# A change to a kernel

A Trainium2 kernel in raw Bass. Each change is traced through the code before it is run; then its result is given, and at the end why.

## The inputs

From the reference program:

~~~python
D_MODEL = 1024
BATCH = 1
SEQ = 1024
DEPTH = 1
DEC_BATCH = 8
DEC_SEQ = 8
PAST_LEN = 8192
PAGE_SIZE = 128
W_LRU = D_MODEL
LRU_BLOCKS = 8
LRU_BW = W_LRU // LRU_BLOCKS
CONV_W = 4
RG_C = 8.0
GLA_HEADS = 4
GLA_DK = (D_MODEL // 2) // GLA_HEADS
GLA_DV = D_MODEL // GLA_HEADS
GATE_RANK = 16
GATE_NORM = 16.0
CHUNK = 64
IN_SIZES = [W_LRU, W_LRU, GLA_HEADS * GLA_DK, GLA_HEADS * GLA_DK,
            GLA_HEADS * GLA_DV, GLA_HEADS * GLA_DV, GATE_RANK, 2 * D_MODEL]
N_IN = sum(IN_SIZES)
IN_SPLITS = [int(s) for s in np.cumsum(IN_SIZES)[:-1]]
EPS = 1e-6
kernel_name = "hawk_gla_parallel_gated_step"
_drawn_inputs = setup_inputs
def setup_inputs(seed: int = 0) -> dict:
    key = jax.random.key(seed)
    ks = jax.random.split(key, 24)
    nrm = lambda k_, shape, s: jax.random.normal(k_, shape, jnp.float32) * s
    u = jax.random.uniform(ks[9], (DEPTH, W_LRU), jnp.float32, 0.9, 0.999)
    s = u ** (1.0 / RG_C)
    lam = jnp.log(s) - jnp.log1p(-s)
    return {
        "x_prompt": nrm(ks[0], (BATCH, SEQ, D_MODEL), 1.0),
        "x_sample": nrm(ks[1], (DEC_BATCH, DEC_SEQ, D_MODEL), 1.0),
        "state_lru_h": nrm(ks[2], (DEPTH, DEC_BATCH, W_LRU), 0.5),
        "state_lru_conv": nrm(ks[3], (DEPTH, DEC_BATCH, CONV_W - 1, W_LRU), 1.0),
        "state_gla": nrm(ks[4], (DEPTH, DEC_BATCH, GLA_HEADS, GLA_DK, GLA_DV), 0.5),
        "norm_g": 1.0 + nrm(ks[5], (DEPTH, D_MODEL), 0.01),
        "w_in": nrm(ks[6], (DEPTH, D_MODEL, N_IN), D_MODEL ** -0.5),
        "conv_w": nrm(ks[7], (DEPTH, CONV_W, W_LRU), CONV_W ** -0.5),
        "conv_b": nrm(ks[8], (DEPTH, W_LRU), 0.01),
        "w_r": nrm(ks[10], (DEPTH, LRU_BLOCKS, LRU_BW, LRU_BW), LRU_BW ** -0.5),
        "b_r": nrm(ks[11], (DEPTH, W_LRU), 0.01),
        "w_i": nrm(ks[12], (DEPTH, LRU_BLOCKS, LRU_BW, LRU_BW), LRU_BW ** -0.5),
        "b_i": nrm(ks[13], (DEPTH, W_LRU), 0.01),
        "lam": lam,
        "w_a2": nrm(ks[14], (DEPTH, GATE_RANK, GLA_HEADS * GLA_DK), GATE_RANK ** -0.5),
        "b_a": nrm(ks[15], (DEPTH, GLA_HEADS * GLA_DK), 0.01),
        "gla_norm_g": 1.0 + nrm(ks[16], (DEPTH, GLA_HEADS * GLA_DV), 0.01),
        "w_lru_o": nrm(ks[17], (DEPTH, W_LRU, D_MODEL), W_LRU ** -0.5),
        "w_gla_o": nrm(ks[18], (DEPTH, GLA_HEADS * GLA_DV, D_MODEL), (GLA_HEADS * GLA_DV) ** -0.5),
        "b_merge": nrm(ks[19], (DEPTH, 2 * D_MODEL), 0.01),
        "w_out": nrm(ks[20], (DEPTH, D_MODEL, D_MODEL), D_MODEL ** -0.5),
        "final_norm_g": 1.0 + nrm(ks[21], (D_MODEL,), 0.01),
    }
def setup_inputs(seed=0):
    import zlib
    import numpy as np
    out = dict(_drawn_inputs(seed))
    spreads = {}
    factors = {'norm_g': 3.746,
     'b_r': 38.698,
     'b_i': 26.418,
     'b_a': 24.294,
     'gla_norm_g': 46.607,
     'b_merge': 28.717,
     'final_norm_g': 30.141,
     'conv_b': 3.263}
    for name, (base, spread) in spreads.items():
        noise = np.random.default_rng([zlib.crc32(name.encode()), seed]).standard_normal(out[name].shape)
        drawn = base * np.exp(spread * noise) if base else spread * noise
        out[name] = __import__('jax').numpy.asarray(drawn.astype(out[name].dtype))
    for name, factor in factors.items():
        out[name] = (out[name] * factor).astype(out[name].dtype)
    return out
~~~

## The kernel

This version passes the check below. Parts that the changes do not touch are left out, as marked.

~~~python
import concourse.bass as bass
from concourse import mybir
from contextlib import ExitStack
F32 = mybir.dt.float32
F32R = mybir.dt.float32r
BF16 = mybir.dt.bfloat16
U32 = mybir.dt.uint32
U16 = mybir.dt.uint16
ALU = mybir.AluOpType
ACT = mybir.ActivationFunctionType
P = 128
D = 1024
KT = D // P
# ... lines 14 to 17 left out
PIECE = 364
PIECES = 3
TOK = PIECE * PIECES
# ... lines 21 to 45 left out
N_LRU, N_MIXA, N_GLA = 0, 2 * KT, 4 * KT
N_GB = N_GLA + 6 * HEADS
N_YB = N_GB + 8
ONE = 1
STARTS_AT_ONE = ("wa2_lo", "ma_ok", "wo_lo", "r_tanh", "i_tanh", "zg_silu", "x_tail", "i_done", "z_silu", "hz_ok",
# ... lines 51 to 66 left out
def build(nc, t, out):
    ctx = ExitStack()
    with ctx:
        base = -(-nc.sbuf_base // 32) * 32
        def at(name, shape, dt, offset):
            return nc.alloc_sbuf_tensor_at(name, shape, dt, offset=base + offset)
        TILE = TOK * 4
        SLOT = -(-TILE // 32) * 32
        o_xn = 0
        o_raw = o_xn + 2 * KT * TILE
# ... lines 77 to 79 left out
        o_const = o_keep + KT * TILE
        xn = at("xn", [P, 2, KT, TOK], F32R, o_xn)
        raw = at("raw", [P, 2, KT, P], F32, o_raw)
        whi = at("whi", [P, 2, KT, P], F32R, o_hi)
        wlo = at("wlo", [P, 2, KT, P], F32R, o_lo)
        keep = at("keep", [P, KT, TOK], F32, o_keep)
        a = [o_const]
        def take(name, shape, dt, size):
            h = at(name, shape, dt, a[0])
# ... lines 89 to 98 left out
        notfirst = take("notfirst", [P, TOK], BF16, TOK * 2)
# ... lines 100 to 103 left out
        wa2 = take("wa2", [3 * A2, P], F32R, P * 4)
        o_alo = a[0]
        alo = take("alo", [3 * A2, TOK], F32R, TILE)
        tails = at("tails", [P, KT, NTAIL], F32, o_alo)
        o_last = o_alo + -(-(PIECES - 1) * PIECE * 4 // 32) * 32
        aw = at("aw", [P, KT, A2], F32R, o_last)
        araw = at("araw", [P, KT, RANK], F32, o_alo + KT * NTAIL * 4)
        assert KT * NTAIL * 4 + KT * RANK * 4 <= o_last - o_alo and o_last + KT * A2 * 4 <= o_alo + TILE
        o_work = a[0]
        w = [o_work]
        def work(name, shape, dt, size):
# ... lines 115 to 120 stand in the diff
        xcs = work("xcs", [P, 2, TOK], F32R, 2 * TILE)
        tr = work("tr", [P, TOK], F32, TILE)
        ti = work("ti", [P, TOK], F32, TILE)
        dec = work("dec", [P, TOK], F32, TILE)
        wt = work("wt", [P, TOK], F32, TILE)
        tz = work("tz", [P, TOK], F32, TILE)
        sz = work("sz", [P, TOK], F32, TILE)
        hh = work("hh", [P, TOK], F32, TILE)
        fix = work("fix", [P, NSEQ], F32, NSEQ * 4)
        graw = work("graw", [P, 2, P], F32, 2 * P * 4)
        ghi = work("ghi", [P, 2, P], F32R, 2 * P * 4)
        glo = work("glo", [P, 2, P], F32R, 2 * P * 4)
        xt = at("xt", [P, TTILES, D], F32, o_work)
# ... lines 134 to 140 stand in the diff
        kb = work("kb", [P, TOK], F32, TILE)
        gb = work("gb", [P, TOK], F32, TILE)
        skey = at("skey", [P, P], F32R, w[0])
        svhi = at("svhi", [P, DV], F32R, w[0] + P * 4)
        svlo = at("svlo", [P, DV], F32R, w[0] + (P + DV) * 4)
        dd = work("dd", [P, TOK], F32, TILE)
        sqs = at("sqs", [P, 2, TOK], F32R, w[0])
        qk = work("qk", [P, 2, TOK], F32, 2 * TILE)
        qks = work("qks", [P, len(SLEVELS), STOK], F32, len(SLEVELS) * STOK * 4)
        vT = work("vT", [P, TOK], F32, TILE)
        vv = work("vv", [P, TTILES, DV], F32, TTILES * DV * 4)
        att = work("att", [P, TTILES, P], F32, TTILES * P * 4)
        skeys = at("skeys", [P, NSEQ, P], F32R, w[0])
        kt = work("kt", [P, TOK], F32, TILE)
# ... lines 155 to 158 left out
        assert w[0] <= nc.sbuf_usable_end - base and o_work + 2 * KT * TILE <= nc.sbuf_usable_end - base
        assert NTAIL * KT * 4 <= TILE
# ... lines 161 to 163 left out
        wos = at("wos", [P, 2, KT, D], F32R, o_xn)
        woraw = at("woraw", [P, D], F32, o_xn + 2 * KT * D * 4)
        mal = at("mal", [P, 2, NTOK], F32, o_glaconst)
        assert o_glaconst + 2 * NTOK * 4 <= o_work
        w[0] = o_work
# ... lines 169 to 174 left out
        ps = ctx.enter_context(nc.psum_tensor("ps", [P, 8, 512], F32))
        bankA, bankB = 0, 3
        bankX, bankR = (slice(6, 8), slice(4, 6)), 2
        def columns(j):
            return slice(j * PIECE, min((j + 1) * PIECE, NTOK))
        def part_of(b, j):
            return ps[:, b + j, 0:columns(j).stop - columns(j).start]
        def slot3(b):
            return ps[:, b:b + PIECES, 0:PIECE]
        def p3(ap):
            return ap.rearrange("p (a b) -> p a b", a=PIECES)
        scratch = nc.dram_tensor("branch_a", (KT, P, TOK), F32, kind="Internal").ap()
        def sem(name):
            return ctx.enter_context(nc.semaphore(name))
        s = {n: sem(n) for n in (
# ... lines 190 to 196 stand in the diff
            "dve_passed", "pe_passed", "sp_passed", "act_passed",
            "alo_in", "alo_hi", "alo_lo", "alo_mm", "alo_first", "alo_ok", "wa2_in", "wa2_hi", "wa2_lo", "att_zero", "c_full", "c_act", "c_dve",
            "g_abs", "g_exp", "g_ln", "g_ok", "b_ok", "q_ok", "k_ok", "lev_d", "lev_e", "lev_qk", "vT_ok",
            "kt_d", "kt_e", "kt_ok", "qb_e", "qb_ok", "dlast_ok", "st_ok", "ktm_ok", "att_step", "st0_in", "st_out", "st0_out",
            "smp_hi", "smp_lo", "smask_ok", "o_sq", "sq_sum", "sq_hi", "sq_lo", "n_rstd", "zg_tanh", "zg_silu", "o_norm", "og0_ok", "og1_ok",
            "gb_tanh0", "gb_tanh1", "wo_in", "wo_hi", "wo_lo", "mal_in0", "mal_in1", "yb_part", "merged0", "merged1",
            "fng_in", "m_hi", "m_lo", "y_mm", "y_res", "y_sq", "y_rms", "y_rstd", "y_ok", "y_out0", "y_out1",
            "ylo_ok", "ylo_add", "yh_mm", "yh_res", "yh_sq", "yh_sum", "yh_rms",
        )}
        s_x = [sem(f"x_in{n}") for n in range(4)]
# ... lines 207 to 215 left out
        assert NSTEP % 2 == 0
# ... lines 217 to 221 left out
        def drained_at(h, n):
            if n < 0:
                assert STEPS[-1][1] == STEPS[n][1]
# ... lines 225 to 252 left out
        def _(sp):
# ... lines 254 to 276 left out
            def load(n, slot, src):
                sp.wait_ge(s["lo_ok"], n - 1)
                sp.sem_inc(s["sp_passed"], 1)
                sp.dma_start(raw[:, slot], src).then_inc(s_raw[slot], 16)
            def load_gates(i):
                sp.dma_start(graw[:, 0], t["w_r"][0][i]).then_inc(s["g_in"], 16)
                sp.dma_start(graw[:, 1], t["w_i"][0][i]).then_inc(s["g_in"], 16)
# ... lines 284 to 286 left out
            with sp.Fori(1, KT) as i:
                load(2 * i, 0, w_in[:, :, bass.ds(i * P + COL_X, P)])
                load(2 * i + 1, 1, w_in[:, :, bass.ds(i * P + COL_Z, P)])
                sp.wait_ge(s["g_lo"], i)
                load_gates(i)
            for i in range(2):
                load(N_MIXA + i, i, w_in[:, :, COL_GA + i * P:COL_GA + (i + 1) * P])
            with sp.Fori(0, KT - 2) as i:
                load(2 * i + N_MIXA + 2, 0, w_in[:, :, bass.ds(i * P + (COL_GA + 2 * P), P)])
                load(2 * i + N_MIXA + 3, 1, w_lo_v[:, :, bass.ds(i * P, P)])
            for i in range(KT - 2, KT):
                load(N_MIXA + KT + i, i % 2, w_lo_v[:, :, i * P:(i + 1) * P])
            with sp.Fori(0, HEADS) as h:
# ... lines 300 to 306 left out
            with sp.Fori(0, KT // 2) as i:
# ... lines 308 to 310 left out
            with sp.Fori(0, KT // 2) as i:
                for j in range(2):
                    load(2 * i + (N_YB + j), (N_YB + j) % 2, w_go_v[:, :, bass.ds(i * 2 * P + j * P, P)])
                    sp.wait_ge(s["job_done"], N_YB)
# ... lines 315 to 318 left out
            sp.wait_ge(s["job_done"], N_YB + KT)
# ... lines 320 to 332 left out
        def _(pool):
# ... lines 334 to 341 left out
            pool.affine_select(out=ident[:, :], in_=ident[:, :], compare_op=ALU.not_equal, fill=1.0, base=0,
                               pattern=[[-1, P]], channel_multiplier=1).then_inc(s["ident_ok"], 1)
            def lo(i, c):
                pool.wait_ge(s["hi_ok"], 2 * i + (c + 1))
                pool.tensor_tensor(wlo[:, c % 2], raw[:, c % 2], whi[:, c % 2].bitcast(F32), ALU.subtract).then_inc(s["lo_ok"], 1)
            def level_masks(levels):
                for l in levels:
                    m = LEVELS[l]
                    for w in range(2):
                        mask = lmask[:, l, w, :]
                        step(pool.memset(mask, 1.0))
                        step(pool.affine_select(out=mask, in_=mask, compare_op=ALU.is_ge, fill=0.0, base=-w * m,
                                                pattern=[[-2 * m, 64 // m], [0, m]], channel_multiplier=1))
                        step(pool.affine_select(out=mask, in_=mask, compare_op=ALU.is_ge, fill=0.0, base=(w + 1) * m - 1,
# ... lines 356 to 362 left out
            step(pool.affine_select(out=smask[0:STOK, :], in_=smask[0:STOK, :], compare_op=ALU.is_ge, fill=0.0, base=0,
                                    pattern=[[-SLEN, NSEQ]], channel_multiplier=1))
            step(pool.affine_select(out=smask[0:STOK, :], in_=smask[0:STOK, :], compare_op=ALU.is_ge, fill=0.0, base=SLEN - 1,
# ... lines 366 to 370 left out
            pool.memset(notfirst[:, NTOK:TOK], 0.0).then_inc(s["masks_ok"], 1)
            lo(1, 1)
            with pool.Fori(2, (N_YB + KT) // 2) as i:
# ... lines 374 to 376 left out
        def _(pe):
            def split_product(dst, wh, wl, mh, ml, first, last):
                pe.matmul(dst, wh, mh, start=first, stop=False)
                pe.matmul(dst, wh, ml, start=False, stop=False)
                return pe.matmul(dst, wl, mh, start=False, stop=last)
            def piece(c, b, mov, j, ks=range(KT)):
                for k in ks:
                    cols = columns(j)
                    ins = split_product(part_of(b, j), whi[:, c % 2, k, :], wlo[:, c % 2, k, :],
                                        mov[:, 0, k, cols], mov[:, 1, k, cols], k == 0, k == KT - 1)
                return ins
            def job(i, c, b, mov):
                pe.wait_ge(s["lo_ok"], 2 * i + (c + 1))
                for j in range(PIECES):
                    ins = piece(c, b, mov, j)
                ins.then_inc(s["job_done"], 1)
# ... lines 393 to 416 left out
            pe.wait_ge(s["lo_ok"], 1)
            piece(0, bankA, xn, 0, FIRST)
            x_transpose(4)
            piece(0, bankA, xn, 0, SECOND)
            x_transpose(5)
            pe.wait_ge(s["lo_ok"], 2)
            piece(1, bankB, xn, 0, FIRST)
            x_transpose(6)
            piece(1, bankB, xn, 0, SECOND)
            x_transpose(7)
            pe.wait_ge(s["x_lo"], 6)
            piece(0, bankA, xn, 1, FIRST)
            x_transpose(8)
            piece(0, bankA, xn, 1, SECOND)
            pe.wait_ge(s["x_lo"], TTILES - 1)
            piece(1, bankB, xn, 1)
# ... lines 433 to 435 left out
            piece(0, bankA, xn, 2).then_inc(s["job_done"], 1)
            piece(1, bankB, xn, 2).then_inc(s["job_done"], 1)
            def gate_pair(i, evacuated, gates):
                pe.wait_ge(s["xc_lo"], i + 1)
                pe.wait_ge(s["g_lo"], i + 1)
                for g in gates:
                    b = (bankA, bankB)[g]
                    if g == 0:
                        pe.wait_ge(s["x_evac"], evacuated)
                        pe.wait_ge(s["r_tanh"], i + ONE)
                    else:
                        pe.wait_ge(s["z_silu"], i + (ONE + 1))
                    for j in range(PIECES):
                        cols = columns(j)
                        ins = split_product(part_of(b, j), ghi[:, g, :], glo[:, g, :], xcs[:, 0, cols], xcs[:, 1, cols],
                                            True, True)
                    ins.then_inc(s["r_done"] if g == 0 else s["i_done"], 1)
            with pe.Fori(0, KT - 1) as i:
                pe.wait_ge(s["x_evac"], i + 1)
                pe.wait_ge(s["r_tanh"], i + ONE)
# ... lines 456 to 462 stand in the diff
            pe.wait_ge(s["i_tanh"], KT + ONE)
            job(0, N_MIXA + 1, bankB, xn)
            pe.wait_ge(s["ga_done"], 1)
            job(0, N_MIXA + 2, bankA, xn)
            pe.wait_ge(s["ga_done"], 2)
            with pe.Fori(0, KT - 3) as i:
                pe.wait_ge(s["ma_ok"], i + ONE)
                pe.wait_ge(s["lo_ok"], 2 * i + (N_MIXA + 4))
                for k in range(KT):
                    pe.wait_ge(s["act_lo"], k + 1)
                    piece(N_MIXA + 3, bankB, act_s, 0, range(k, k + 1))
                piece(N_MIXA + 3, bankB, act_s, 1)
                piece(N_MIXA + 3, bankB, act_s, 2).then_inc(s["job_done"], 1)
                pe.wait_ge(s["ga_done"], i + 3)
                job(i, N_MIXA + 4, bankA, xn)
            pe.wait_ge(s["ma_ok"], KT - 3 + ONE)
            job(0, N_MIXA + 2 * KT - 3, bankB, act_s)
            pe.wait_ge(s["ga_done"], KT)
            job(0, N_MIXA + 2 * KT - 2, bankA, act_s)
            pe.wait_ge(s["ma_ok"], KT - 2 + ONE)
            job(0, N_MIXA + 2 * KT - 1, bankB, act_s)
            pe.wait_ge(s["h_tail"], KT)
# ... lines 485 to 489 left out
            for j in range(PIECES):
                for k in range(KT):
                    for r in range(2):
                        ins = pe.matmul(ps[0:2 * RANK, bankA + j, 0:PIECE], aw[:, k, :], xn[:, r, k, j * PIECE:(j + 1) * PIECE],
# ... lines 494 to 497 left out
            pe.wait_ge(s["lo_ok"], N_GLA + 1)
            piece(N_GLA, bankA, xn, 0)
            piece(N_GLA, bankA, xn, 1)
            pe.wait_ge(s["alo_ok"], PIECES)
            piece(N_GLA, bankA, xn, 2).then_inc(s["job_done"], 1)
            pe.wait_ge(s["tails_ok"], 2)
            pe.wait_ge(s["ma_ok"], KT + ONE)
            with pe.Fori(0, HEADS) as h:
# ... lines 506 to 508 left out
                def gate(j):
                    def emit(b):
                        return pe.matmul(ps[:, b, 0:PIECE], wa2[:, :], alo[:, j * PIECE:(j + 1) * PIECE], start=True, stop=True)
# ... lines 512 to 564 left out
                def part(c, b, j, ks=range(KT)):
                    ins = piece(N_GLA + c, b, xn, j, ks)
                    if j == PIECES - 1 and ks[-1] == KT - 1:
                        ins.then_inc(s["job_done"], 1)
# ... lines 569 to 596 left out
                def start_job(c):
                    pe.wait_ge(s["lo_ok"], 6 * h + (N_GLA + c + 1))
# ... lines 599 to 691 left out
            pe.wait_ge(s["act_lo"], 2 * KT)
            with pe.Fori(0, KT // 2) as i:
                for j, b in ((0, bankA), (1, bankB)):
                    pe.wait_ge(gb_tanh[j], KT // 2 + ONE)
                    pe.wait_ge(merged[j], i + ONE)
                    job(i, N_YB + j, b, act_s)
# ... lines 698 to 726 left out
            with pe.Fori(1, NCHUNK // 2) as i:
# ... lines 728 to 735 left out
        def _(act):
            def hi(i, c):
                act.wait_ge(s_raw[c % 2], 16 * i + 16 * (c // 2 + 1))
                if not isinstance(i, int) or c >= 2:
                    act.wait_ge(s["job_done"], 2 * i + (c - 1))
                act.activation(whi[:, c % 2], raw[:, c % 2], ACT.Copy).then_inc(s["hi_ok"], 1)
# ... lines 742 to 744 left out
            def x_rms(n):
# ... lines 746 to 750 left out
                act.activation(rstd[0:nr, n:n + 1], ssum[0:nr, n:n + 1], ACT.Sqrt, scale=1.0 / D, bias=ssum[0:nr, 31:32]).then_inc(s["x_rms"], 1)
            def x_hi(n):
                nr = x_rows[n][2]
                act.wait_ge(s["x_T"], n + 1)
                act.activation(xn[:, 0, :, n * P:n * P + nr].rearrange("p (a c) n -> p a c n", a=2),
                               ps[:, bankX[n % 2], :].rearrange("p a (c n) -> p a c n", n=P)[:, :, :, 0:nr],
                               ACT.Copy).then_inc(s["x_hi"], 1)
            x_rms(0)
            x_rms(1)
            for n in range(TTILES):
# ... lines 761 to 763 left out
                if n == 1:
                    hi(0, 0)
                if n == 3:
                    hi(0, 1)
# ... lines 768 to 770 left out
            act.activation(tiny[:, 0, :], tiny[:, 0, :], ACT.Exp, scale=-1.0).then_inc(s["tiny_ok"], 1)
            act.wait_ge(s["x_T"], TTILES)
            act.wait_ge(s["x_lo"], TTILES)
            def evacuate_x(i):
                act.wait_ge(s["x_tail"], i + ONE)
                act.activation(xbuf[:, HIST:HIST + 2 * PIECE].rearrange("p (a b) -> p a b", a=2), ps[:, bankA:bankA + 2, 0:PIECE], ACT.Copy)
                act.activation(xbuf[:, HIST + 2 * PIECE:XS], ps[:, bankA + 2, 0:SEQ - 2 * PIECE], ACT.Copy)
                act.activation(xbuf[:, XS:XW].rearrange("p (q n) -> p q n", q=NSEQ)[:, :, HIST:HIST + SLEN],
                               ps[:, bankA + 2, SEQ - 2 * PIECE:NTOK - 2 * PIECE].rearrange("p (q n) -> p q n", q=NSEQ),
                               ACT.Copy).then_inc(s["x_evac"], 1)
            def gate_hi(i):
                act.wait_ge(s["g_in"], 32 * (i + 1))
                act.activation(ghi[:, :, :], graw[:, :, :], ACT.Copy).then_inc(s["g_hi"], 1)
            def conv_hi(i):
                act.wait_ge(s["conv_step"], 8 * (i + 1))
                act.activation(xcs[:, 0, :], xc[:, :], ACT.Copy).then_inc(s["xc_hi"], 1)
            def z_tanh(i):
                act.wait_ge(s["job_done"], 2 * i + 2)
                act.wait_ge(s["z_silu"], i + ONE)
                act.activation(p3(tz[:, :]), slot3(bankB), ACT.Tanh, scale=0.5).then_inc(s["z_tanh"], 1)
            def i_gate_tanh(i, dst):
                act.wait_ge(s["dvec_ok"], 1)
                act.wait_ge(s["i_done"], i + (ONE + 1))
                if dst is ti:
                    act.wait_ge(s["hz_ok"], i + ONE)
                act.activation(p3(dst[:, :]), slot3(bankB), ACT.Tanh, scale=0.5, bias=dvec[:, i, V_BI:V_BI + 1]).then_inc(s["i_tanh"], 1)
            def r_gate_tanh(i):
                act.wait_ge(s["r_done"], i + 1)
                act.activation(p3(tr[:, :]), slot3(bankA), ACT.Tanh, scale=0.5, bias=dvec[:, i, V_BR:V_BR + 1]).then_inc(s["r_tanh"], 1)
            def decay(i, dst):
                act.wait_ge(s["r_tanh"], i + (ONE + 1))
                act.activation(dst[:, :], tr[:, :], ACT.Exp, scale=dvec[:, i, V_NC:V_NC + 1], bias=dvec[:, i, V_NC:V_NC + 1]).then_inc(s["a_ok"], 1)
                if dst is not dec:
                    act.wait_ge(s["u_ok"], i)
                act.activation(wt[:, :], tr[:, :], ACT.Tanh, scale=dvec[:, i, V_C:V_C + 1], bias=dvec[:, i, V_C:V_C + 1]).then_inc(s["t_ok"], 1)
            def decay_root(i):
                act.wait_ge(s["w_ok"], i + 1)
                act.activation(wt[:, :], wt[:, :], ACT.Sqrt, scale=0.25).then_inc(s["m_ok"], 1)
            hi(0, 2)
            evacuate_x(0)
            gate_hi(0)
            z_tanh(0)
            hi(0, 3)
            conv_hi(0)
            def act_step(i):
                act.wait_ge(s["job_done"], 2 * i + 3)
                evacuate_x(i + 1)
                i_gate_tanh(i, ti)
                r_gate_tanh(i)
                hi(i, 4)
                gate_hi(i + 1)
                decay(i, dec)
                conv_hi(i + 1)
            with act.Fori(0, KT - 2) as i:
                act_step(i)
                decay_root(i)
# ... lines 827 to 833 stand in the diff
            i_gate_tanh(KT - 1, late[:, 0, :])
            decay(KT - 1, late[:, 1, :])
# ... lines 836 to 844 stand in the diff
                act.activation(p3(keep[:, i, :]), slot3(b), ACT.Tanh, scale=0.5, bias=dvec[:, i, V_BMA:V_BMA + 1]).then_inc(s["ga_done"], 1)
# ... lines 846 to 857 stand in the diff
            gate_a(2, bankA, N_MIXA + 3)
            hi(0, N_MIXA + 4)
            act.wait_ge(s["act_lo"], KT)
            with act.Fori(0, KT - 3) as i:
                hi(i, N_MIXA + 5)
                store_a(i)
                gate_a(i + 3, bankA, 2 * i + (N_MIXA + 5))
                hi(i, N_MIXA + 6)
            hi(0, N_MIXA + 2 * KT - 1)
            store_a(KT - 3)
            hi(0, N_MIXA + 2 * KT)
            store_a(KT - 2)
            hi(0, N_MIXA + 2 * KT + 1)
            store_a(KT - 1)
            act.wait_ge(s["tails_T"], 1)
            for j in range(PIECES):
                act.wait_ge(s["alo_mm"], j + 1)
                for r in (0, 2):
                    ins = act.activation(alo[r * A2:(r + 1) * A2, j * PIECE:(j + 1) * PIECE], ps[0:A2, bankA + j, 0:PIECE], ACT.Copy)
                ins.then_inc(s["alo_first"], 1)
            act.wait_ge(s["ma_out"], 16 * KT)
            for n in range(2):
                act.activation(trow[:, n * 512:(n + 1) * 512], ps[0:NTAIL, 6 + n, :], ACT.Copy).then_inc(s["tails_ok"], 1)
# ... lines 881 to 884 left out
            def wa2_high(h):
                act.wait_ge(s["wa2_in"], 96 * h + 96)
                act.activation(wa2[:, :], wa2_raw[:, :], ACT.Copy).then_inc(s["wa2_hi"], 1)
            def act_head(h, last):
                def job_at(c):
                    act.wait_ge(s["job_done"], 6 * h + (N_GLA + c + 1))
                def full(name):
                    act.wait_ge(s["c_full"], full_at(h, name))
                def token_tiles(prefix, dst, groups):
                    for name in groups:
                        g = "abc".index(name)
                        full(prefix + name)
                        if g < 2:
                            act.activation(dst(4 * g, 4, P), ps[:, bank(prefix + name), :].rearrange("p (c n) -> p c n", n=P),
                                           ACT.Copy).then_inc(s["c_act"], 1)
                        else:
                            act.activation(dst(8, 1, STOK), ps[0:STOK, bank(prefix + name), 0:P].rearrange("p (c n) -> p c n", n=P),
                                           ACT.Copy).then_inc(s["c_act"], 1)
                def level_exp(l):
# ... lines 904 to 906 left out
                    for which, sign in ((0, -1.0), (1, 1.0)):
                        v = half(ring[l % 2][:, 0:n], m, which)
                        ins = act.activation(v, v, ACT.Exp, scale=sign / GATE_NORM)
                    ins.then_inc(s["lev_e"], 1)
                job_at(0)
                act.activation(p3(qb[:, :]), slot3(bankA), ACT.Copy, scale=float(DK) ** -0.5).then_inc(s["q_ok"], 1)
                hi(3 * h, N_GLA + 2)
                act.wait_ge(s["og0_ok"], h + ONE)
                for j in range(PIECES):
                    full(f"g{j}")
                    act.sem_inc(s["act_passed"], 1)
                    act.activation(gb[:, j * PIECE:(j + 1) * PIECE], ps[:, bank(f"g{j}"), 0:PIECE], ACT.Identity,
# ... lines 919 to 922 left out
                act.activation(dd[:, :], dd[:, :], ACT.Exp, scale=-1.0).then_inc(s["g_exp"], 1)
# ... lines 924 to 927 left out
                act.activation(p3(kb[:, :]), slot3(bankB), ACT.Copy).then_inc(s["k_ok"], 1)
                level_exp(0)
                level_exp(1)
                hi(3 * h, N_GLA + 3)
# ... lines 932 to 935 left out
                act.activation(p3(vT[:, :]), slot3(bankA), ACT.Copy).then_inc(s["vT_ok"], 1)
                hi(3 * h, N_GLA + 4)
# ... lines 938 to 947 left out
                act.activation(p3(vT[:, :]), slot3(bankB), ACT.Copy).then_inc(s["vT_ok"], 1)
                hi(3 * h, N_GLA + 5)
                token_tiles("vt1", value1, "a")
                act.activation(dlast[:, 0:NCHUNK], gb[:, CHUNK - 1:SEQ:CHUNK], ACT.Exp, scale=1.0 / GATE_NORM)
                act.activation(dlast[:, NCHUNK:NCHUNK + NSEQ], gb[:, SEQ + SLEN - 1:NTOK:SLEN], ACT.Exp, scale=1.0 / GATE_NORM).then_inc(s["dlast_ok"], 1)
                act.wait_ge(s["kt_d"], h + 1)
                act.activation(kt[:, 0:NTOK], kt[:, 0:NTOK], ACT.Exp, scale=1.0 / GATE_NORM).then_inc(s["kt_e"], 1)
                act.wait_ge(s["lev_qk"], len(LEVELS) * (h + 1))
                act.activation(dd[:, :], gb[:, :], ACT.Exp, scale=1.0 / GATE_NORM).then_inc(s["qb_e"], 1)
                token_tiles("vt1", value1, "bc")
                job_at(4)
                act.activation(p3(vT[:, :]), slot3(bankA), ACT.Tanh, scale=0.5).then_inc(s["zg_tanh"], 1)
                hi(3 * h, N_GLA + 6)
                token_tiles("kT", key, "abc")
                for n in range(2):
                    full(f"att{n}")
                    act.activation(att[:, 4 * n + 1:4 * n + 4:2, :], ps[:, bank(f"att{n}"), 0:2 * P].rearrange("p (c n) -> p c n", n=P),
                                   ACT.Copy).then_inc(s["c_act"], 1)
                act.wait_ge(s["qb_ok"], h + 1)
                act.wait_ge(*emptied(h, "kTc"))
                act.activation(skey[0:STOK, :], kT[0:STOK, NCHUNK, :], ACT.Copy)
                for r in range(2):
                    ins = act.activation(svhi[r * STOK:(r + 1) * STOK, :], vv[0:STOK, NCHUNK, :], ACT.Copy)
# ... lines 971 to 973 left out
                act.activation(p3(vT[:, :]), slot3(bankB), ACT.Tanh, scale=0.5).then_inc(s["zg_tanh"], 1)
                for g in range(2):
                    for d in range(VH):
                        full(f"O{g}{d}")
                        act.activation(oo[d][:, g * 512:(g + 1) * 512], ps[:, bank(f"O{g}{d}"), :], ACT.Copy).then_inc(s["c_act"], 1)
# ... lines 979 to 981 left out
                def squares_hi(m):
                    cols = (slice(0, SEQ), slice(SEQ, TOK))[m]
                    act.wait_ge(s["sq_sum"], 2 * h + (m + 1))
                    act.activation(sqs[:, 1, cols], qk[:, 0, cols], ACT.Copy).then_inc(s["sq_hi"], 1)
# ... lines 986 to 991 left out
                act.activation(oo[1][:, SEQ:NTOK], ps[:, bank("Os"), STOK:2 * STOK], ACT.Copy).then_inc(s["c_act"], 1)
# ... lines 993 to 1003 left out
                act.activation(inv[:, :], inv[:, :], ACT.Exp, scale=-0.5).then_inc(s["n_rstd"], 1)
# ... lines 1005 to 1014 left out
            def gated_hi(i):
                act.activation(act_s[:, 0, i, :], keep[:, i, :], ACT.Copy).then_inc(s["act_hi"], 1)
            def gate_b(i, j):
                act.wait_ge(s["act_lo"], 2 * i + (KT + j + 1))
                act.wait_ge(s["job_done"], 2 * i + (N_GB + j + 1))
# ... lines 1020 to 1031 left out
            def w_out_hi(i, j):
                act.wait_ge(s["wo_in"], 32 * i + 16 * (j + 1))
                act.activation(wos[:, 0, 2 * i + j, :], woraw[:, :], ACT.Copy).then_inc(s["wo_hi"], 1)
            with act.Fori(0, KT // 2 - 1) as i:
                for j in range(2):
                    w_out_hi(i, j)
                    act.wait_ge(s["job_done"], 2 * i + (N_YB + j + 1))
# ... lines 1039 to 1049 left out
            act.wait_ge(s["job_done"], N_YB + KT - 1)
            act.wait_ge(merged[1], KT // 2 - 1 + ONE)
            act.wait_ge(merged[0], KT // 2 + ONE)
            act.activation(ms[0][:, 0, 0:KT - 1, :], keep[:, 0:KT - 1, 0:P], ACT.Copy).then_inc(s["m_hi"], 1)
            act.wait_ge(s["job_done"], N_YB + KT)
            act.wait_ge(merged[1], KT // 2 + ONE)
            act.activation(ms[0][:, 0, KT - 1, :], keep[:, KT - 1, 0:P], ACT.Copy).then_inc(s["m_hi"], 1)
            for n in range(LAST):
                nr = x_rows[ORDER[n]][2]
                merged_hi(n + 1)
                if n == SAMPLE:
                    act.wait_ge(s["y_mm"], n + 1)
                    act.activation(ylo[:, :].rearrange("p (a b) -> p a b", a=2), ps[STOK:P, bankB:bankB + 2, :], ACT.Copy,
                                   scale=0.25).then_inc(s["ylo_ok"], 1)
# ... lines 1064 to 1074 left out
            act.activation(rstd[:, 16 + LAST:17 + LAST], ssum[:, 17 + LAST:18 + LAST], ACT.Sqrt, scale=1.0 / D,
                           bias=ssum[:, 16 + LAST:17 + LAST]).then_inc(s["yh_rms"], 1)
        @block.vector
        def _(dve):
            dve.memset(ssum[:, 31:32], EPS).then_inc(s["eps_ok"], 1)
            dve.memset(rows[:, :], 0.0).then_inc(s["pad_ok"], 1)
            dve.memset(xn[:, :, :, NTOK:TOK].bitcast(F32), 0.0)
            dve.memset(ps[:, bankA + 2:bankB + 3:3, NTOK - 2 * PIECE:PIECE], 0.0).then_inc(s["pad_ok"], 1)
            dve.wait_ge(s["ng_in"], 16)
            def x_lo(n):
# ... lines 1085 to 1087 left out
                for a in range(2):
                    ks = slice(a * KT // 2, (a + 1) * KT // 2)
                    ins = dve.tensor_tensor(xn[:, 1, ks, cols], ps[:, bankX[n % 2], :].rearrange("p a (c n) -> p a c n", n=P)[:, a, :, 0:nr],
                                            xn[:, 0, ks, cols].bitcast(F32), ALU.subtract)
# ... lines 1092 to 1115 left out
            tiny_step(dve.tensor_scalar(r, e, 2.0, None, ALU.add))
# ... lines 1117 to 1120 left out
            for c in (15, 13, 11, 9, 7, 5, 3):
                tiny_step(dve.scalar_tensor_tensor(q, q, 1.0 / c, r, ALU.add, ALU.mult))
            tiny_step(dve.scalar_tensor_tensor(q, q, 1.0, e, ALU.add, ALU.mult))
            tiny_step(dve.tensor_scalar(mx, vec[:, :, R_LAM], -1.0, 0.0, ALU.mult, ALU.max))
            tiny_step(dve.scalar_tensor_tensor(v, q, 2.0, mx, ALU.mult, ALU.add))
# ... lines 1126 to 1131 left out
            dve.memset(xc[:, NTOK:TOK], 0.0)
            hist = xbuf[:, XS:XW].rearrange("p (q n) -> p q n", q=NSEQ)
            def conv(i):
                dve.tensor_copy(hist[:, :, 0:HIST], vec[:, i, R_CS:NROW].rearrange("p (q n) -> p q n", q=NSEQ)).then_inc(s["hist_ok"], 1)
                dve.wait_ge(s["hist_ok"], i + 1)
                dve.wait_ge(s["x_evac"], i + 1)
# ... lines 1138 to 1140 left out
                for k in range(CONV):
                    wk = vec[:, i, R_CONVW + k:R_CONVW + k + 1]
                    for which, (dst, src) in enumerate(((xcp, xbuf[:, k:k + SEQ]), (xcq, hist[:, :, k:k + SLEN]))):
                        if k == 0:
                            ins = dve.tensor_scalar(dst, src, wk, vec[:, i, R_CONVB:R_CONVB + 1], ALU.mult, ALU.add)
                        else:
                            dve.wait_ge(s["conv_step"], 8 * i + (2 * k - 1 + which))
                            ins = dve.scalar_tensor_tensor(dst, src, wk, dst, ALU.mult, ALU.add)
                        ins.then_inc(s["conv_step"], 1)
                dve.tensor_copy(tails[:, i, T_C:T_C + HIST], xbuf[:, SEQ:SEQ + HIST])
                dve.tensor_copy(tails[:, i, T_C + HIST:NTAIL].rearrange("p (q n) -> p q n", q=NSEQ),
                                hist[:, :, SLEN:SLEN + HIST]).then_inc(s["x_tail"], 1)
                dve.wait_ge(s["g_hi"], i + 1)
                dve.tensor_tensor(glo[:, :, :], graw[:, :, :], ghi[:, :, :].bitcast(F32), ALU.subtract).then_inc(s["g_lo"], 1)
            def conv_lo(i):
                dve.wait_ge(s["xc_hi"], i + 1)
                dve.tensor_tensor(xcs[:, 1, :], xc[:, :], xcs[:, 0, :].bitcast(F32), ALU.subtract).then_inc(s["xc_lo"], 1)
            def z_silu(i, dst):
                if dst is sz:
                    dve.wait_ge(s["hz_ok"], i + ONE)
                dve.wait_ge(s["z_tanh"], i + 1)
                dve.scalar_tensor_tensor(p3(dst[:, :]), p3(tz[:, :]), 1.0, slot3(bankB), ALU.add, ALU.mult).then_inc(s["z_silu"], 1)
            def gated_input(i, ti):
                dve.wait_ge(s["i_tanh"], i + (ONE + 1))
                dve.scalar_tensor_tensor(ti[:, :], ti[:, :], 1.0, xc[:, :], ALU.add, ALU.mult).then_inc(s["i_x"], 1)
            def input_scale(i, dec):
# ... lines 1167 to 1170 left out
                dve.scalar_tensor_tensor(wt[:, :], hh[:, :], 1.0, wt[:, :], ALU.add, ALU.mult).then_inc(s["w_ok"], 1)
            def recurrence(i, gate, ti, dec):
# ... lines 1173 to 1180 left out
                dve.tensor_tensor(first_u, first_u, fix[:, :], ALU.add).then_inc(s["fix_step"], 1)
                dve.memset(first_a, 0.0).then_inc(s["fix_step"], 1)
                dve.wait_ge(s["fix_step"], 3 * i + 3)
                dve.tensor_tensor_scan(hh[:, :], dec[:, :], ti[:, :], 0.0, ALU.mult, ALU.add).then_inc(s["h_ok"], 1)
                dve.wait_ge(s["h_ok"], i + 1)
                dve.wait_ge(s["z_silu"], i + (ONE + 1))
                dve.tensor_tensor(keep[:, i, :], hh[:, :], gate[:, :], ALU.mult).then_inc(s["hz_ok"], 1)
                dve.tensor_copy(tails[:, i, T_H:T_H + 1], hh[:, SEQ - 1:SEQ])
                dve.tensor_copy(tails[:, i, T_H + 1:T_H + 1 + NSEQ], hh[:, SEQ + SLEN - 1:NTOK:SLEN]).then_inc(s["h_tail"], 1)
            conv(0)
            z_silu(0, sz)
            conv_lo(0)
            with dve.Fori(0, KT - 2) as i:
                gated_input(i, ti)
                conv(i + 1)
                input_scale(i, dec)
                conv_lo(i + 1)
                recurrence(i, sz, ti, dec)
                z_silu(i + 1, sz)
# ... lines 1200 to 1218 stand in the diff
                dve.wait_ge(s["ga_done"], i + 1)
                dve.wait_ge(s["job_done"], done)
                dve.scalar_tensor_tensor(p3(keep[:, i, :]), p3(keep[:, i, :]), 1.0, slot3(b), ALU.add, ALU.mult).then_inc(s["ma_ok"], 1)
            with dve.Fori(0, KT - 2) as i:
                merge_a(i, bankB, 2 * i + (N_MIXA + 4))
            merge_a(KT - 2, bankA, N_MIXA + 2 * KT - 1)
            merge_a(KT - 1, bankB, N_MIXA + 2 * KT)
            for j in range(PIECES):
                cols = slice(j * PIECE, (j + 1) * PIECE)
                dve.wait_ge(s["alo_first"], j + 1)
                dve.tensor_tensor(alo[A2:2 * A2, cols], ps[0:A2, bankA + j, 0:PIECE], alo[0:A2, cols].bitcast(F32),
                                  ALU.subtract).then_inc(s["alo_ok"], 1)
# ... lines 1231 to 1238 left out
            def wa2_low(h):
                dve.wait_ge(s["wa2_hi"], h + 1)
                dve.tensor_tensor(wa2[2 * A2:3 * A2, :], wa2_raw[2 * A2:3 * A2, :], wa2[2 * A2:3 * A2, :].bitcast(F32),
                                  ALU.subtract).then_inc(s["wa2_lo"], 1)
            def dve_head(h, last):
                def full(name):
                    dve.wait_ge(s["c_full"], full_at(h, name))
                def distance(l):
# ... lines 1247 to 1251 left out
                    dve.tensor_tensor(ring[l % 2][:, 0:n].rearrange("p (n m) -> p n m", m=2 * m), v,
                                      v[:, :, m - 1:m].to_broadcast([P, n // (2 * m), 2 * m]), ALU.subtract).then_inc(s["lev_d"], 1)
# ... lines 1254 to 1290 left out
                dve.scalar_tensor_tensor(gb[:, :], gb[:, :], 0.0, dd[:, :], ALU.min, ALU.subtract).then_inc(s["g_ok"], 1)
                dve.wait_ge(s["g_ok"], h + 1)
                dve.tensor_tensor_scan(gb[:, :], notfirst[:, :], gb[:, :], 0.0, ALU.mult, ALU.add).then_inc(s["b_ok"], 1)
# ... lines 1294 to 1305 left out
                for l in range(1, len(LEVELS)):
# ... lines 1307 to 1309 left out
                    if l == len(LEVELS) - 2:
                        dve.wait_ge(s["lev_qk"], h * len(LEVELS) + (l + 1))
                        for c0, c1, n in ((0, SEQ, CHUNK), (SEQ, NTOK, SLEN)):
                            v = gb[:, c0:c1].rearrange("p (c n) -> p c n", n=n)
                            ins = dve.tensor_tensor(kt[:, c0:c1].rearrange("p (c n) -> p c n", n=n),
                                                    v[:, :, n - 1:n].to_broadcast([P, (c1 - c0) // n, n]), v, ALU.subtract)
# ... lines 1316 to 1333 left out
                dve.scalar_tensor_tensor(p3(keep[:, 2 * h, :]), p3(vT[:, :]), 1.0, slot3(bankA), ALU.add, ALU.mult).then_inc(s["zg_silu"], 1)
                dve.wait_ge(s["dlast_ok"], h + 1)
                dve.wait_ge(s["st_out"], 16 * h + ONE)
                for n in range(NCHUNK // 2):
# ... lines 1338 to 1341 left out
                    else:
                        dve.wait_ge(*emptied(h, f"KV{n - 1}"))
                        ins = dve.scalar_tensor_tensor(st[:, 2 * n, :], st[:, 2 * n - 1, :], dlast[:, 2 * n:2 * n + 1], ps[:, b, 0:DV],
                                                       ALU.mult, ALU.add)
                    ins.then_inc(s["st_ok"], 1)
                    dve.wait_ge(s["st_ok"], (NCHUNK // 2) * h + (n + 1))
                    dve.scalar_tensor_tensor(st[:, 2 * n + 1, :], st[:, 2 * n, :], dlast[:, 2 * n + 1:2 * n + 2], ps[:, b, DV:2 * DV],
                                             ALU.mult, ALU.add).then_inc(s["c_dve"], 1)
                dve.wait_ge(s["smp_hi"], h + 1)
                dve.tensor_tensor(skey[STOK:P, :], kT[0:STOK, NCHUNK, :], skey[0:STOK, :].bitcast(F32), ALU.subtract)
                dve.memset(svlo[STOK:P, :].bitcast(F32), 0.0)
                dve.tensor_tensor(svlo[0:STOK, :], vv[0:STOK, NCHUNK, :], svhi[0:STOK, :].bitcast(F32), ALU.subtract).then_inc(s["smp_lo"], 1)
# ... lines 1354 to 1356 left out
                def add_squares(m):
                    cols = (slice(0, SEQ), slice(SEQ, TOK))[m]
                    dve.wait_ge(s["o_sq"], 4 * h + (2 * m + 2))
                    dve.tensor_tensor(qk[:, 0, cols], qk[:, 0, cols], qk[:, 1, cols], ALU.add).then_inc(s["sq_sum"], 1)
                    dve.wait_ge(s["sq_hi"], 2 * h + (m + 1))
                    dve.tensor_tensor(sqs[:, 0, cols], qk[:, 0, cols], sqs[:, 1, cols].bitcast(F32), ALU.subtract).then_inc(s["sq_lo"], 1)
                dve.wait_ge(s["zg_tanh"], 2 * h + 2)
                dve.scalar_tensor_tensor(p3(keep[:, 2 * h + 1, :]), p3(vT[:, :]), 1.0, slot3(bankB), ALU.add, ALU.mult).then_inc(s["zg_silu"], 1)
                add_squares(0)
                add_squares(1)
                def add_outer(n):
                    full(f"sKV{n}")
                    for c in range(2):
                        q = 2 * n + c
                        ins = dve.scalar_tensor_tensor(st0[:, q, :], st0[:, q, :], dlast[:, NCHUNK + q:NCHUNK + q + 1],
                                                       ps[:, bank(f"sKV{n}"), c * DV:(c + 1) * DV], ALU.mult, ALU.add)
                    ins.then_inc(s["c_dve"], 1)
                def gated_output(d):
                    dve.scalar_tensor_tensor(oo[d][:, :], oo[d][:, :], vec[:, 2 * h + d, R_GN:R_GN + 1], inv[:, :], ALU.mult, ALU.mult).then_inc(s["o_norm"], 1)
                    dve.wait_ge(s["o_norm"], 2 * h + (d + 1))
                    dve.tensor_tensor(keep[:, 2 * h + d, :], keep[:, 2 * h + d, :], oo[d][:, :], ALU.mult).then_inc(s[f"og{d}_ok"], 1)
                add_outer(0)
                add_outer(1)
                if not last:
                    wa2_low(h + 1)
                dve.wait_ge(s["n_rstd"], h + 1)
                dve.wait_ge(s["zg_silu"], 2 * h + (ONE + 2))
                gated_output(0)
                add_outer(2)
                add_outer(3)
                gated_output(1)
            wa2_low(0)
            with dve.Fori(0, HEADS - 1) as h:
                dve_head(h, False)
# ... lines 1391 to 1397 stand in the diff
                b = (bankA, bankB)[j]
                dve.wait_ge(s["wo_hi"], 2 * i + (j + 1))
                dve.tensor_tensor(wos[:, 1, 2 * i + j, :], woraw[:, :], wos[:, 0, 2 * i + j, :].bitcast(F32), ALU.subtract).then_inc(s["wo_lo"], 1)
                tile = keep[:, 2 * i + j, :]
                dve.wait_ge(s["job_done"], 2 * i + (N_YB + j + 1))
                dve.scalar_tensor_tensor(p3(tile), p3(tile), 1.0, slot3(b), ALU.add, ALU.mult).then_inc(s["yb_part"], 1)
                dve.wait_ge(s["yb_part"], 2 * i + (j + 1))
                dve.wait_ge(mal_in[j], 16 * (i + 1))
                dve.tensor_tensor(tile[:, 0:NTOK], tile[:, 0:NTOK], mal[:, j, :], ALU.add).then_inc(merged[j], 1)
            def first_lo(m):
                ks = (slice(0, KT - 1), slice(KT - 1, KT))[m]
                dve.wait_ge(s["m_hi"], m + 1)
                dve.tensor_tensor(ms[1][:, 0, ks, :], keep[:, ks, 0:P], ms[0][:, 0, ks, :].bitcast(F32), ALU.subtract).then_inc(s["m_lo"], 1)
            with dve.Fori(0, KT // 2 - 1) as i:
# ... lines 1412 to 1417 left out
            def merged_lo(n):
# ... lines 1419 to 1425 left out
                dve.tensor_tensor(dst, keep[:, :, r0:r0 + nr], ms[0][:, n % 2, :, 0:nr].bitcast(F32),
                                  ALU.subtract).then_inc(s["m_lo"], 1)
            for n in range(LAST):
# ... lines 1429 to 1438 left out
                ins = dve.scalar_tensor_tensor(y.rearrange("p (a b) -> p a b", a=2), ps[0:nr, b:b + 2, :], 0.25,
                                               xr[0:nr, n % 2, :].rearrange("p (a b) -> p a b", a=2), ALU.mult, ALU.add)
                if n == SAMPLE:
# ... lines 1442 to 1444 left out
                    ins = dve.tensor_tensor(y, y, ylo[:, :], ALU.add)
# ... lines 1446 to 1455 left out
            for e in range(2):
                dve.wait_ge(s["yh_mm"], e + 1)
                dve.scalar_tensor_tensor(y[:, halves[e]], ps[:, bankA + e, :], 0.25, xr[:, LAST % 2, halves[e]], ALU.mult, ALU.add).then_inc(s["yh_res"], 1)
                if e == 0:
                    dve.wait_ge(s["yh_sq"], 1)
                    dve.tensor_scalar(ssum[:, 16 + LAST:17 + LAST], ssum[:, 16 + LAST:17 + LAST], 1.0 / D, EPS, ALU.mult, ALU.add).then_inc(s["yh_sum"], 1)
# ... lines 1462 to 1486 left out
~~~

## The check

Each version is built for the chip and then run in the instruction-level simulator with its race detector on. The run must end, and the outputs must be finite and agree with the reference within bounds. A version can fail by a data race, a semaphore race, a deadlock, NaN or inf, wrong values, a read of memory that it has not written, or a refusal by the build. The simulator fills memory that was never written with NaN and refuses most reads of bytes that still belong to an earlier tile.

## Change 1, to the kernel above

~~~diff
--- before.py
+++ after.py
@@ -115,6 +115,7 @@
             h = at(name, shape, dt, w[0])
             w[0] += -(-size // 32) * 32
             return h
+        w[0] += 2 * TILE
         xbuf = work("xbuf", [P, XW], F32, XW * 4)
         xc = work("xc", [P, TOK], F32, TILE)
         late = at("late", [P, 2, TOK], F32, w[0])
@@ -134,7 +135,8 @@
         ngb = at("ngb", [P, D], F32, o_work + TTILES * D * 4)
         junk0 = at("junk0", [P, D], F32, o_work + (TTILES + 1) * D * 4)
         rows = at("rows", [NROW, D], F32, o_work + (TTILES + 2) * D * 4)
-        act_s = at("act_s", [P, 2, KT, TOK], F32R, o_work)
+        assert w[0] <= nc.sbuf_usable_end - base
+        act_s = at("act_s", [P, KT, 2, TOK], F32R, o_work)[:, :, :, :].rearrange("p k r n -> p r k n")
         trow = at("trow", [NTAIL, D], F32, o_keep)
         w[0] = o_work
         qb = work("qb", [P, TOK], F32, TILE)
@@ -190,7 +192,7 @@
             "rows_in", "ng_in", "ident_ok", "rows_T", "vec_ok", "dvec_ok", "tiny_ok", "masks_ok", "pool_step",
             "x_sq", "x_rms", "x_rstd", "x_scaled", "x_T", "x_hi", "x_lo", "pad_ok", "eps_ok",
             "hi_ok", "lo_ok", "job_done",
-            "g_in", "g_hi", "g_lo", "x_evac", "hist_ok", "conv_step", "x_tail", "xc_hi", "xc_lo", "z_tanh", "z_silu",
+            "g_in", "g_hi", "g_lo", "x_evac", "hist_ok", "conv_step", "x_tail", "xc_hi", "xc_lo", "z_part", "z_tanh", "z_silu",
             "r_done", "i_done", "r_tanh", "i_tanh", "a_ok", "t_ok", "i_x", "a_sq", "w_ok", "m_ok", "u_ok",
             "fix_step", "h_ok", "hz_ok", "h_tail", "tails_T", "tails_ok", "tails_out",
             "act_hi", "act_lo", "ga_done", "ma_ok", "ma_out",
@@ -456,7 +458,10 @@
                 job(i, N_LRU + 2, bankA, xn)
                 gate_pair(i, i + 2, (1, 0))
                 pe.wait_ge(s["i_tanh"], i + (ONE + 1))
-                job(i, N_LRU + 3, bankB, xn)
+                pe.wait_ge(s["lo_ok"], 2 * i + (N_LRU + 4))
+                piece(N_LRU + 3, bankB, xn, 0)
+                piece(N_LRU + 3, bankB, xn, 1).then_inc(s["z_part"], 1)
+                piece(N_LRU + 3, bankB, xn, 2).then_inc(s["job_done"], 1)
             gate_pair(KT - 1, KT, (0, 1))
             pe.wait_ge(s["r_tanh"], KT + ONE)
             job(0, N_MIXA, bankA, xn)
@@ -827,7 +832,15 @@
                 z_tanh(i + 1)
                 hi(i, 5)
             act_step(KT - 2)
-            z_tanh(KT - 1)
+            def activation_hi(i):
+                act.activation(act_s[:, 0, i, :], keep[:, i, :], ACT.Copy).then_inc(s["act_hi"], 1)
+            act.wait_ge(s["hz_ok"], 1 + ONE)
+            activation_hi(0)
+            act.wait_ge(s["z_part"], KT - 1)
+            act.wait_ge(s["z_silu"], KT - 1 + ONE)
+            act.activation(tz[:, 0:2 * PIECE].rearrange("p (a b) -> p a b", a=2), ps[:, bankB:bankB + 2, 0:PIECE], ACT.Tanh, scale=0.5).then_inc(s["z_tanh"], 1)
+            act.wait_ge(s["job_done"], 2 * KT)
+            act.activation(tz[:, 2 * PIECE:TOK], ps[:, bankB + 2, 0:PIECE], ACT.Tanh, scale=0.5).then_inc(s["z_tanh"], 1)
             r_gate_tanh(KT - 1)
             decay_root(KT - 2)
             hi(KT - 2, 5)
@@ -836,9 +849,6 @@
             decay_root(KT - 1)
             act.wait_ge(s["alo_in"], 16)
             act.activation(aw[:, :, 0:RANK], araw[:, :, :], ACT.Copy).then_inc(s["alo_hi"], 1)
-            hi(0, N_MIXA + 2)
-            act.wait_ge(s["hz_ok"], KT + ONE)
-            act.wait_ge(s["x_tail"], KT + ONE)
             def gate_a(i, b, done):
                 act.wait_ge(s["job_done"], done)
                 act.sem_inc(s["act_passed"], 1)
@@ -846,12 +856,13 @@
             def store_a(i):
                 act.wait_ge(s["ma_ok"], i + (ONE + 1))
                 act.dma_start(scratch[i], keep[:, i, :]).then_inc(s["ma_out"], 16)
-            for k in range(3):
-                act.activation(act_s[:, 0, k, :], keep[:, k, :], ACT.Copy).then_inc(s["act_hi"], 1)
+            hi(0, N_MIXA + 2)
             act.wait_ge(s["act_lo"], 1)
             gate_a(0, bankA, N_MIXA + 1)
-            with act.Fori(3, KT) as i:
-                act.activation(act_s[:, 0, i, :], keep[:, i, :], ACT.Copy).then_inc(s["act_hi"], 1)
+            act.wait_ge(s["h_tail"], KT)
+            act.wait_ge(s["x_tail"], KT + ONE)
+            with act.Fori(1, KT) as i:
+                activation_hi(i)
             act.wait_ge(s["act_lo"], 3)
             gate_a(1, bankB, N_MIXA + 2)
             hi(0, N_MIXA + 3)
@@ -1200,19 +1211,25 @@
             gated_input(KT - 2, ti)
             conv(KT - 1)
             conv_lo(KT - 1)
+            def activation_lo(i, done):
+                dve.wait_ge(s["act_hi"], done)
+                dve.tensor_tensor(act_s[:, 1, i, :], keep[:, i, :], act_s[:, 0, i, :].bitcast(F32), ALU.subtract).then_inc(s["act_lo"], 1)
+            dve.wait_ge(s["z_tanh"], KT)
+            part01 = tz[:, 0:2 * PIECE].rearrange("p (a b) -> p a b", a=2)
+            dve.scalar_tensor_tensor(part01, part01, 1.0, ps[:, bankB:bankB + 2, 0:PIECE], ALU.add, ALU.mult)
+            dve.wait_ge(s["z_tanh"], KT + 1)
+            part2 = tz[:, 2 * PIECE:TOK]
+            dve.scalar_tensor_tensor(part2, part2, 1.0, ps[:, bankB + 2, 0:PIECE], ALU.add, ALU.mult).then_inc(s["z_silu"], 1)
             input_scale(KT - 2, dec)
-            z_silu(KT - 1, tz)
+            activation_lo(0, 1)
             recurrence(KT - 2, sz, ti, dec)
             gated_input(KT - 1, late[:, 0, :])
             dve.wait_ge(s["h_tail"], KT - 1)
             input_scale(KT - 1, late[:, 1, :])
             recurrence(KT - 1, tz, late[:, 0, :], late[:, 1, :])
-            def split_operand(first):
-                with dve.Fori(0, KT) as i:
-                    dve.wait_ge(s["act_hi"], i + (first + 1))
-                    dve.tensor_tensor(act_s[:, 1, i, :], keep[:, i, :], act_s[:, 0, i, :].bitcast(F32), ALU.subtract).then_inc(s["act_lo"], 1)
             dve.wait_ge(s["h_tail"], KT)
-            split_operand(0)
+            with dve.Fori(1, KT) as i:
+                activation_lo(i, i + 1)
             dve.wait_ge(s["alo_hi"], 1)
             dve.tensor_tensor(aw[:, :, RANK:2 * RANK], araw[:, :, :], aw[:, :, 0:RANK].bitcast(F32), ALU.subtract).then_inc(s["alo_lo"], 1)
             def merge_a(i, b, done):
@@ -1391,7 +1408,8 @@
             dve_head(HEADS - 1, True)
             dve.wait_ge(s["st_out"], 16 * HEADS + ONE)
             dve.wait_ge(s["st0_out"], 16 * HEADS + ONE)
-            split_operand(KT)
+            with dve.Fori(0, KT) as i:
+                activation_lo(i, i + (KT + 1))
             dve.wait_ge(gb_tanh[0], KT // 2 + ONE)
             dve.wait_ge(gb_tanh[1], KT // 2 + ONE)
             def merge(i, j):
~~~

### Trace

1. Hunks in order.
 - `w[0] += 2 * TILE`: every LRU work tile moves up.
 - `act_s`: from `[P, 2, KT, TOK]` to `[P, KT, 2, TOK]` seen through a rearrange; an assert is added.
 - New semaphore `z_part`.
 - PE: last job of the LRU loop split, incrementing `z_part` after piece 1.
 - ACT: `activation_hi(0)` early; last z tanh in two parts (banks 3,4, then 5).
 - ACT: `hi(0, N_MIXA + 2)` moved; the `hz_ok` KT+ONE wait goes; `gate_a(0)` comes before the `h_tail`/`x_tail` waits.
 - DVE: last z silu in two parts, placed before `input_scale(KT - 2)`; `activation_lo(0, 1)` early; Fori(1, KT) for the rest.
 - DVE: second use of `act_s` written as `activation_lo(i, i + (KT + 1))`.

2. Layout. TILE = 1092*4 = 4368, rounded to 4384 by `work`; 2*TILE = 8736 = 273*32, so alignment holds. With XW = 1115 (4480 bytes rounded), the tiles relative to `o_work` are: xbuf 8736, xc 13216, late/xcs 17600, tr 26336, ti 30720, dec 35104, wt 39488, tz 43872, sz 48256, hh 52640, fix 57024, graw 57056, ghi 58080, glo up to 60128. `act_s` ends at 16*4368 = 69888, and the existing assert bounds `o_work + 2 * KT * TILE`, so there is room.

3. Do the shifted tiles hit live input staging? `xt` is 0..36864, `rows` 45056..49152. `graw` was at 48320, inside `rows`, and is now clear of it. ACT waits `x_T` and `x_lo` for all TTILES before `evacuate_x(0)`. The DVE memset of `xc[:, NTOK:TOK]` lands at 17568, in `xt` tile 4 instead of tile 2; it follows the `x_lo` definition in program order, but the calls are left out. No fault shown.

4. Is the AP legal? `act_s[:, 0, i, :]` now indexes an AP with a loop value; `scratch[i]` already does so on an AP in `store_a`. The partition stays dim 0 and the last dim is contiguous. Closed by those shapes.

5. PE split. The wait `lo_ok >= 2*i + 4` equals that of `job(i, 3)`. Trips i = 0..6 give `z_part` 1..7; ACT waits KT-1 = 7, met only on the last trip. `job_done` still rises once, to 16, which ACT awaits before bank 5. Matmuls complete in program order by the Trainium skill's tensor engine page, so `z_part` on the last matmul of piece 1 covers banks 3 and 4.

6. Can banks collide? ACT reads 3,4 while PE writes 5. DVE reads 3,4 after `z_tanh >= 8` while ACT may read 5; DVE reads 5 after `z_tanh >= 9`. Different banks do not collide. PE's next write to bankB, the i gate, waits `z_silu >= 9`, incremented by the second DVE part. DVE is strict FIFO on the skill's pages, so the first part is finished too. Each part has one PSUM input.

7. Counts. `z_tanh(0)` plus loop calls 1..6 give 7; the two parts give 8 and 9, matching waits KT and KT+1. ACT's wait `z_silu >= KT - 1 + ONE` = 8 is met by `z_silu(6, sz)`, which frees `tz`. `recurrence(KT - 1, tz, ...)` waits `z_silu >= 9`, covering both tz halves.

8. Is there a cycle? DVE now waits for z before `input_scale(6)`. PE's last loop trip needs `x_evac` 8, `z_silu` 8 and `i_tanh` 8, all before `input_scale(6)`; `lo_ok` 16 follows `hi(5, 5)`. Then PE's r gate uses bankA only, ACT takes `r_gate_tanh(7)`, and `decay_root(6)` meets `w_ok` 7 from DVE. No cycle.

9. Early block 0. ACT waits `hz_ok >= 2`, reached by `recurrence(0)`; it writes 0..4368. `activation_lo(0, 1)` waits `act_hi >= 1` and writes 4368..8736, ending where xbuf starts. `act_lo >= 1` precedes `gate_a(0)`, which overwrites `keep[:, 0]`. DVE then still writes `keep[:, 7]`: disjoint.

10. Blocks 1..7, first use. ACT waits `h_tail >= 8`, incremented after the last `keep` write and the last read of `hh`; `x_tail >= 9` frees xbuf. `i_done` was awaited by `i_gate_tanh(7)`, so PE has left xcs, ghi and glo. DVE's half i waits `act_hi >= i + 1`, inheriting all that. `gate_a(1)` needs `act_lo` 2 and waits 3. The first use closes.

11. Second use. The layout changed here as well. Before, `act_s[:, 0]` was 0..34944 and `act_s[:, 1]` 34944..69888. Now `gated_hi(i)` writes i*8736..i*8736+4368: block 4 at 34944..39312, block 5 at 43680..48048, block 6 at 52416..56784, block 7 at 61152..65520. ACT thus writes bytes that only the DVE low half wrote before.

12. Which GLA tiles lie there? Sum: qb 0, kb 4384, gb 8768, dd 13152, qk 17536, qks 26272; with 3 levels of 64 tokens, vT at 27040; vv 31424..40640, att ..45248, kt 45248..49632, with `skeys` also at 45248 (4096 bytes). Block 5 covers part of `skeys`; the tiles after kt are left out. `st` and `st0` (8 slices of 1024 bytes each) are not printed; any 8192-byte tile inside the old low half meets at least one new hi block.

13. Who orders those writes? DVE has `dve.wait_ge(s["st_out"], 16 * HEADS + ONE)` and `dve.wait_ge(s["st0_out"], 16 * HEADS + ONE)` just before its low halves, so the output DMAs of `st` and `st0` read bytes of the old low half. `gated_hi` has no wait: `act.activation(act_s[:, 0, i, :], keep[:, i, :], ACT.Copy)`. Had ACT waited for those DMAs, the DVE waits would be redundant, since the low half also waits `act_hi`. That points to ACT running ahead of the state stores, harmless while its half ended at 34944.

14. Can another chain protect it? The last `keep` products come from `gated_output(1)`, after `add_outer(3)`; the st0 store can start only after that. `og1_ok` orders ACT behind DVE but not behind a DMA, whose completion has a fixed cost of about 2 µs in the skill's DMA page. Similarly `sKV2` and `sKV3` may still read `skeys` when block 5 is written, if ACT starts after `n_rstd`. The `gated_hi` calls and waits around them are left out, so this is strong but not proven.

15. The DVE count for the second use: waits 9..16 on `act_hi`, the same values as `split_operand(KT)`. It closes.

16. Weighing. The LRU end, counts and banks close; no deadlock or stale operand appears. The open fault is the second use of the interleaved `act_s`: ACT's high blocks move into tiles guarded only by DVE's `st_out`/`st0_out` waits. The forecast is a data race between `gated_hi` and the state output DMAs or late PE reads, with some chance that an unprinted ACT wait covers it.

Verdict before the run: it fails with a data race (chance of passing: 42 in 100).

### Result

The version passed the check. It also gave the right result on a Trainium2 chip.

## Why change 1 passed

A near version failed with a data race:

~~~text
RaceCondition: Single-core race (core 0)
WRITE(keep_53) without proper synchronization with prior op READ(keep_53) which is DVE instruction #266, but this WRITE is only synchronized with DVE instructions through #265.
Prior Instruction I-4700 : DVE TensorTensor out=[dt.float32r@act_s_89_set:R[DVE_tmp_4717][[17472, 128], [1, 1092]]] in=[dt.float32@keep_53_set:R[DVE_tmp_4705][[8736, 128], [1, 1092]], dt.float32@act_s_89_set:R[DVE_tmp_4711][[17472, 128], [1, 1092]]] op=AluOpType.subtract  update:S[act_lo]++1
[cut]
~~~

From that version to this one:

~~~diff
--- before.py
+++ after.py
@@ -864,5 +864,5 @@
             with act.Fori(1, KT) as i:
                 activation_hi(i)
-            act.wait_ge(s["act_lo"], 2)
+            act.wait_ge(s["act_lo"], 3)
             gate_a(1, bankB, N_MIXA + 2)
             hi(0, N_MIXA + 3)
~~~

The place where the near version broke is the overlap of `gate_a` with the low-half split. DVE's `activation_lo(i, i + 1)` still reads `keep[:, i, :]` while ACT starts to overwrite those blocks. `activation_lo(0, 1)` brings `act_lo` to 1, loop trip 1 brings it to 2, and trip 2, which reads `keep[:, 2, :]`, brings it to 3.

After `act.wait_ge(s["act_lo"], 3)` ACT runs both `gate_a(1, bankB, N_MIXA + 2)` and `gate_a(2, bankA, N_MIXA + 3)`. The next wait on `act_lo`, `act.wait_ge(s["act_lo"], KT)`, comes only later. The one wait must therefore cover block 2 as well as block 1. The PE job behind `gate_a(2, ...)` reads `xn`, so its `job_done` says nothing about the split.

The near version waited for 2. Its message has a write of `keep` synchronized through DVE #265, and a prior read by DVE #266, the `act_s` subtract that updates `act_lo`. The message does not name the write. Likely #265 is trip 1, #266 is trip 2, and the write is `gate_a(2, ...)`. The rule comes from the code's counts: the wait must reach the increment of the last reader overwritten before the next wait.

For the early block, `w[0] += 2 * TILE` keeps bytes 0..8736 clear of `xbuf`, and `act_lo` 1 precedes `gate_a(0, ...)`.

The trace in hindsight. Step 13 went wrong. From `dve.wait_ge(s["st_out"], 16 * HEADS + ONE)` and the `st0_out` wait it inferred that ACT runs ahead of the state stores, because ACT waits would make DVE's redundant. A wait on DVE is no evidence that ACT lacks one, and the place of `st` was assumed too. Step 14 built a race on both. Neither printed line establishes an unordered pair, and the run found none.

Step 10 stopped too early: "`gate_a(1)` needs `act_lo` 2 and waits 3". That surplus should have been explained. The next calls are `hi(0, N_MIXA + 3)` and `gate_a(2, bankA, N_MIXA + 3)`, before `act.wait_ge(s["act_lo"], KT)`. Reading on would have shown that 3 is exactly what `keep[:, 2, :]` needs. No step visited `gate_a(2, ...)`.

The recounted offsets, the `z_tanh` values 8 and 9 and the `act_hi` values 9 to 16 hold. Step 12's 3 small levels rest on a `SLEVELS` that is not printed.

To carry over. When a split of a buffer overlaps with writes back into it, check each counted wait against every overwrite up to the next wait, not only the one directly below. A wait on one engine is no evidence that another engine has none.
